# A change to a kernel

A Trainium2 kernel in Tile. Each change is traced through the code before it is run; then its result is given, and at the end why.

## The inputs

From the reference program:

~~~python
D_MODEL = 1024
BATCH = 1
SEQ = 2048
DEPTH = 1
MIX_WIDTH = D_MODEL
SSD_WIDTH = MIX_WIDTH // 2
SSD_HEADDIM = 64
SSD_HEADS = SSD_WIDTH // SSD_HEADDIM
SSD_GROUPS = 2
SSD_STATE = 128
SSD_CONV = 5
SSD_CHUNK = 128
RWKV_WIDTH = MIX_WIDTH - SSD_WIDTH
RWKV_HEADSIZE = 64
RWKV_HEADS = RWKV_WIDTH // RWKV_HEADSIZE
DECAY_LORA = 64
ICLR_LORA = 64
GATE_LORA = 128
D_FF = 4 * D_MODEL
ALPHA = float((2 * DEPTH) ** 0.25)
BETA = float((8 * DEPTH) ** -0.25)
LN_EPS = 1e-5
RMS_EPS = 1e-5
GN_EPS = 64e-5
SSD_XBC = SSD_WIDTH + 2 * SSD_GROUPS * SSD_STATE
SSD_COLS = SSD_WIDTH + SSD_XBC + 2 * SSD_HEADS
RWKV_COLS = 3 * RWKV_WIDTH + DECAY_LORA + ICLR_LORA + GATE_LORA
IN_COLS = SSD_COLS + RWKV_COLS
kernel_name = "hymba_ssd_rwkv7_deepnorm_encoder"
_first_inputs = setup_inputs
_narrow_inputs = setup_inputs
~~~

The reference program's inputs, by name, type and shape:

~~~text
x: float32 [1, 2048, 1024]
ln0_g: float32 [1024]
ln0_b: float32 [1024]
w_in: float32 [1, 1024, 3344]
conv_w: float32 [1, 5, 1024]
conv_b: float32 [1, 1024]
dt_bias: float32 [1, 2, 8]
a_log: float32 [1, 2, 8]
d_skip: float32 [1, 8]
ssd_norm_g: float32 [1, 512]
mu_rwkv: float32 [1, 1792]
w0: float32 [1, 2, 512]
w_up: float32 [1, 2, 64, 512]
a0: float32 [1, 2, 512]
a_up: float32 [1, 2, 64, 512]
g_up: float32 [1, 128, 512]
k_k: float32 [1, 512]
k_a: float32 [1, 512]
r_k: float32 [1, 8, 64]
lnx_g: float32 [1, 512]
lnx_b: float32 [1, 512]
w_out: float32 [1, 1024, 1024]
ln1_g: float32 [1, 1024]
ln1_b: float32 [1, 1024]
w_fc: float32 [1, 1024, 4096]
w_proj: float32 [1, 4096, 1024]
ln2_g: float32 [1, 1024]
ln2_b: float32 [1, 1024]
~~~

## The kernel

This version passes the check below. Parts that the changes do not touch are left out, as marked.

~~~python
from contextlib import ExitStack
import numpy as np
import concourse.bass as bass
import concourse.tile as tile
from concourse import mybir
from concourse._compat import with_exitstack
F32 = mybir.dt.float32
F32R = mybir.dt.float32r
AF = mybir.ActivationFunctionType
ALU = mybir.AluOpType
PSUM = bass.MemoryType.PSUM
DRAM = bass.MemoryType.DRAM
P = 128
T = 2048
D = 1024
NT = T // P
KC = D // P
NB = T // 512
DFF = 4096
UN = T // P
ALPHA = float(2 ** 0.25)
LN_EPS = 1e-5
RMS_EPS = 1e-5
GN_EPS = 64e-5
KAPPA = float(np.exp(np.float64(-0.5)))
_PP = {}
_n = 0
for _name, _w in (("convw", 40), ("convb", 8), ("mu", 14), ("w0", 8), ("a0", 8), ("k_k", 4), ("k_a", 4),
                  ("r_k", 4), ("lnx_g", 4), ("lnx_b", 4), ("ng", 4), ("dskip", 4)):
    _PP[_name] = _n
    _n += _w
NPP = _n
C_ID, C_MU, C_ML, C_MLX, C_ONE, C_BLK, C_HSEL, C_N = 0, 128, 256, 384, 512, 640, 768, 770
R_CEN, R_LMASK, R_OFF, R_HALF, R_I32, R_IDQ, R_N = 0, 128, 256, 320, 322, 354, 482
def _consts():
    c = np.zeros((P, C_N), np.float32)
    r = np.zeros((P, R_N), np.float32)
    i = np.arange(P)
    c[:, C_ID:C_ID + P] = np.eye(P)
    c[:, C_MU:C_MU + P] = i[:, None] <= i[None, :]
    c[:, C_ML:C_ML + P] = i[:, None] >= i[None, :]
    c[:, C_MLX:C_MLX + P] = i[:, None] < i[None, :]
    c[:, C_ONE:C_ONE + P] = 1.0
    same = (i[:, None] // 64) == (i[None, :] // 64)
    c[:, C_BLK:C_BLK + P] = same
    c[:, C_HSEL] = i < 64
    c[:, C_HSEL + 1] = i >= 64
    r[:, R_CEN:R_CEN + P] = np.eye(P) - same / 64.0
    s, t = i % 64, np.arange(64)
    r[:, R_LMASK:R_LMASK + 64] = s[:, None] < t[None, :]
    r[:, R_LMASK + 64:R_LMASK + 128] = s[:, None] <= t[None, :]
    r[:, R_OFF:R_OFF + 64] = (s[:, None] // 32 == t[None, :] // 32) & (s[:, None] % 32 < 16) & (t[None, :] % 32 >= 16)
    r[:, R_HALF:R_HALF + 2] = (i[:, None] // 16) % 2 == np.arange(2)[None, :]
    r[:, R_I32:R_I32 + 32] = i[:, None] % 32 == np.arange(32)[None, :]
    q = np.zeros((2, 64, 8, 16), np.float32)
    for s in range(16):
        q[s % 2, :, s // 2, s] = 1.0
    r[:, R_IDQ:R_IDQ + P] = q.reshape(P, P)
    return c, r
def _pack(a):
    pp = np.zeros((P, NPP), np.float32)
    def put(name, cols):
        pp[:, _PP[name]:_PP[name] + cols.shape[1]] = cols
    ch = lambda v: np.asarray(v).reshape(-1, P).T
    put("convw", np.asarray(a["conv_w"][0]).T.reshape(8, P, 5).transpose(1, 0, 2).reshape(P, 40))
    put("convb", ch(a["conv_b"][0]))
    put("mu", ch(a["mu_rwkv"][0]))
    put("w0", ch(a["w0"][0]))
    put("a0", ch(a["a0"][0]))
    for n in ("k_k", "k_a", "r_k", "lnx_g", "lnx_b"):
        put(n, ch(np.asarray(a[n][0]).reshape(-1)))
    put("ng", ch(a["ssd_norm_g"][0]))
    put("dskip", ch(np.repeat(np.asarray(a["d_skip"][0]), 64)))
    return pp
DMS = (1, 1, 1, 1)
DCS = (1, 1, 0, 1, 1, 0)
PN = 3
PCN = 1
PYN = 1
PGN = 2
PH = 0.3
ML = 0.5
IL = 0.0
KP = 0
DP = 0
PS = 0
IH = 0.4
RORD = (0, 4, 1, 5, 8, 2, 9, 6, 3, 7, 10, 11)
G0 = 2
EVB = {'u': 2, 'sg': 2, 'acc': 2, 'o': 4, 'ld': 3}
XB = 5
NS = 1
ES = 0
SS = 0
R0 = 1.0
R1 = 1.0
R2 = 1.0
OG = 1
FA = 19
FL = 0.4
FH = 1.0
CA = 1
TA = 1
L0 = 0
P0 = 0
HL = 2
CUTS = ([3, 6, 9, 12], [3, 6, 9, 12], [3, 6, 9, 12], [3, 6, 9, 12])
FB = 1
DM2 = (1, 1, 1, 0)
DC2 = (1, 1, 0, 1, 1, 0)
U2 = 17
FE = 1
B_G = 3
B_2 = 2
LR = 0.5
LD = 2
NZ = 2
PC = 0
PM = 0
PI = 0
PP_ = 0
RATE = 4.0
SR = 48.0
NU = 4
AH = 3
MG = 1
class K:
    pass
def setup(k, ctx, tc, I, out, dbg):
    nc = tc.nc
    k.tc, k.nc, k.I, k.out, k.dbg = tc, nc, I, out, dbg
    k.cp = ctx.enter_context(tc.tile_pool(name="consts", bufs=1))
    k.dr = ctx.enter_context(tc.tile_pool(name="scratch", bufs=1, space=DRAM))
    k.cst = k.cp.tile([P, C_N], F32, name="cst")
    nc.sync.dma_start(k.cst, I["consts"])
    k.pp = k.cp.tile([P, NPP], F32, name="pp")
    nc.sync.dma_start(k.pp, I["pp"])
    k.ident = k.cst[:, C_ID:C_ID + P]
    k.eps = k.cp.tile([P, 3], F32, name="eps")
    for j, e in enumerate((LN_EPS, 4.0 * RMS_EPS, GN_EPS)):
        nc.vector.memset(k.eps[:, j:j + 1], e)
    k.mu1 = k.cp.tile([P, 14], F32, name="mu1")
    k.muh = k.cp.tile([P, 14], F32, name="muh")
    mu = k.pp[:, _PP["mu"]:_PP["mu"] + 14]
    nc.vector.tensor_scalar(k.mu1, mu, -1.0, 1.0, ALU.mult, ALU.add)
    nc.vector.tensor_scalar(k.muh, mu, 0.5, None, ALU.mult)
    for name, w in (("convw", 48), ("w0", 16)):
        part = k.pp[:, _PP[name]:_PP[name] + w]
        nc.vector.tensor_scalar(part, part, 0.5, None, ALU.mult)
    k.kah = k.cp.tile([P, 4], F32, name="kah")
    nc.vector.tensor_scalar(k.kah, k.pp[:, _PP["k_a"]:_PP["k_a"] + 4], 0.5, None, ALU.mult)
    k.ka1 = k.cp.tile([P, 4], F32, name="ka1")
    nc.vector.tensor_scalar(k.ka1, k.kah, -1.0, 1.0, ALU.mult, ALU.add)
    k.kkh = k.cp.tile([P, 4], F32, name="kkh")
    nc.vector.tensor_scalar(k.kkh, k.pp[:, _PP["k_k"]:_PP["k_k"] + 4], 0.5, None, ALU.mult)
    k.dtraw = k.cp.tile([P, NT, 16], F32, name="dtraw")
    halo = k.cp.tile([P, 22, 4], F32, name="halo")
    k.halo = {kd: halo[:, j] for j, kd in enumerate([("conv", i) for i in range(8)] + [("rw", i) for i in range(14)])}
    k.hD = [k.dr.tile([P, D], F32, name=f"hD{i}") for i in range(NT)]
    k.xg = [k.dr.tile([4, P, T], F32, name=f"xg{g}") for g in range(2)]
    k.zg = [k.dr.tile([2, P, T], F32, name=f"zg{g}") for g in range(2)]
    k.ysD = [k.dr.tile([2, P, T], F32, name=f"ysD{g}") for g in range(2)]
    k.rk = [k.dr.tile([6, P, T], F32, name=f"rk{g}") for g in range(2)]
    k.bkD = [[k.dr.tile([4, P, T], F32, name=f"bk{g}{d}") for d in range(2)] for g in range(2)]
    k.loD = [k.dr.tile([P, T], F32, name=f"loD{i}") for i in range(2)]
    k.aD = [[k.dr.tile([2, P, T], F32, name=f"aD{g}{d}") for d in range(2)] for g in range(2)]
    k.eD = [[k.dr.tile([2, P, UN * 257], F32, name=f"eD{g}{d}") for d in range(2)] for g in range(2)]
    k.pend = k.cp.tile([P, 2, 2, 2, UN, 2], F32, name="pend")
    k.bD = [k.dr.tile([2, P, T], F32, name=f"bD{g}") for g in range(2)]
    k.gD = [k.dr.tile([2, P, T], F32, name=f"gD{g}") for g in range(2)]
    k.yaD = [k.dr.tile([4, P, T], F32, name=f"yaD{g}") for g in range(2)]
    k.sst = k.cp.tile([P, 2, NT], F32, name="sst")
    k.yS = [k.dr.tile([2, P, T], F32, name=f"yS{g}") for g in range(2)]
    k.yR = [k.dr.tile([2, P, T], F32, name=f"yR{g}") for g in range(2)]
    k.yD = [y[g][i] for y in (k.yS, k.yR) for g in range(2) for i in range(2)]
def ppc(k, name, j):
    c = _PP[name] + j
    return k.pp[:, c:c + 1]
def row_bcast(ap, n):
    return ap.rearrange("(o n) -> o n", o=1).broadcast_to([P, n])
def ln_stats(k, pool, x, eps):
    nc = k.nc
    st = pool.tile([P, 2, 6], F32, name="ln_st")
    for h in range(2):
        nc.vector.bn_stats(st[:, h], x[:, 512 * h:512 * h + 512])
    mv = pool.tile([P, 2], F32, name="ln_mv")
    nc.vector.bn_aggr(mv, st)
    sd = pool.tile([P, 1], F32, name="ln_sd")
    nc.scalar.activation(sd, mv[:, 1:2], AF.Sqrt, bias=eps)
    rs = pool.tile([P, 1], F32, name="ln_rs")
    nc.vector.reciprocal(rs, sd)
    return mv[:, 0:1], rs
def transpose_split(k, src, hi, lo, tok, eng=None):
    nc = k.nc
    for q in range(2):
        pt = k.bank(4, P)
        for j in range(4):
            c = 4 * q + j
            nc.tensor.transpose(pt[:, j], src[:, c * P:(c + 1) * P], k.ident)
        nc.scalar.copy(hi[:, 4 * q:4 * q + 4, tok:tok + P], pt)
        (eng or nc.vector).tensor_tensor(lo[:, 4 * q:4 * q + 4, tok:tok + P], pt, hi[:, 4 * q:4 * q + 4, tok:tok + P], ALU.subtract)
BASE = {"rw": 1552, "dt": 1536, "conv": 512, "z": 0}
class Projection:
    def __init__(self, k, wp, ev):
        self.k, self.wp, self.ev = k, wp, ev
    def weights(self, kind, i):
        k, nc, wp = self.k, self.k.nc, self.wp
        col = BASE[kind] + P * i
        wh = wp.tile([P, KC, P], F32R, name="wh")
        wl = wp.tile([P, KC, P], F32R, name="wl")
        for q in range(2):
            cs = slice(4 * q, 4 * q + 4)
            w = self.tile("ld")[:, :512].rearrange("p (c m) -> p c m", c=4)
            nc.sync.dma_start(w, k.I["w_in"][512 * q:512 * q + 512, col:col + P].rearrange("(c p) m -> p c m", p=P))
            nc.scalar.copy(wh[:, cs], w)
            nc.gpsimd.tensor_tensor(wl[:, cs], w, wh[:, cs], ALU.subtract)
        return wh, wl
    def matmuls(self, w, hh, hl):
        k, nc = self.k, self.k.nc
        wh, wl = w
        pt = k.psg.tile([P, 512], F32, name=k.psg_name)
        for c in range(KC):
            nc.tensor.matmul(pt, wh[:, c], hh[:, c], start=(c == 0), stop=False)
            nc.tensor.matmul(pt, wl[:, c], hh[:, c], start=False, stop=False)
            nc.tensor.matmul(pt, wh[:, c], hl[:, c], start=False, stop=(c == KC - 1))
            if c % 2:
                yield pt
    def tile(self, name):
        return self.ev.tile([P, 518], F32, name=name, bufs=EVB[name])
    def halo(self, kind, i, n, pt, left, right):
        k, nc = self.k, self.k.nc
        u = self.tile("u")
        edge = k.halo[kind, i]
        if n == 0:
            nc.vector.memset(u[:, 0:left], 0.0)
        else:
            nc.vector.tensor_copy(u[:, 0:left], edge[:, 0:left])
        if n == NB - 1:
            nc.vector.memset(u[:, left + 512:left + 512 + right], 0.0)
        nc.scalar.copy(u[:, left:left + 512], pt)
        if n < NB - 1:
            nc.vector.tensor_copy(edge[:, 0:left], u[:, 512:512 + left])
        return u
    def store(self, dst, n, lag, o):
        lo = 512 * n - lag
        hi = T if n == NB - 1 else 512 * n + 512 - lag
        s = max(0, -lo)
        self.k.nc.sync.dma_start(dst[:, max(lo, 0):hi], o[:, s:hi - lo])
    def evac(self, kind, i, n, pt):
        k, nc, tile, store = self.k, self.k.nc, self.tile, self.store
        if kind == "dt":
            u = tile("u")
            nc.scalar.copy(u[:, :512], pt)
            yield
            tp = k.bank(4, P)
            for j in range(4):
                nc.tensor.transpose(tp[:, j], u[:, j * P:(j + 1) * P], k.ident)
            nc.vector.tensor_copy(k.dtraw[:, 4 * n:4 * n + 4], tp[:, :, 0:16])
            return
        if kind == "z":
            s = tile("sg")
            nc.scalar.activation(s[:, :512], pt, AF.Tanh, scale=0.5)
            o = tile("o")
            nc.vector.scalar_tensor_tensor(o[:, :512], s[:, :512], 1.0, pt, ALU.add, ALU.mult)
            nc.sync.dma_start(k.zg[i // 2][i % 2, :, 512 * n:512 * n + 512], o[:, :512])
            return
        if kind == "conv":
            u = self.halo(kind, i, n, pt, 4, 2)
            N = 514 if n == NB - 1 else 512
            a = tile("acc")
            cw = _PP["convw"] + 5 * i
            nc.scalar.activation(a[:, :N], u[:, 0:N], AF.Identity, scale=k.pp[:, cw:cw + 1], bias=ppc(k, "convb", i))
            for j in range(1, 5):
                nc.vector.scalar_tensor_tensor(a[:, :N], u[:, j:j + N], k.pp[:, cw + j:cw + j + 1], a[:, :N], ALU.mult, ALU.add)
            s = tile("sg")
            nc.scalar.activation(s[:, :N], a[:, :N], AF.Tanh)
            o = tile("o")
            nc.vector.scalar_tensor_tensor(o[:, :N], s[:, :N], 1.0, a[:, :N], ALU.add, ALU.mult)
            g, j = (i // 2, i % 2) if i < 4 else (i % 2, i // 2)
            store(k.xg[g][j], n, 2, o)
            return
        q, p = i // 4, i % 4
        g, pr = p // 2, p % 2
        N = 513 if n == NB - 1 else 512
        lo = max(512 * n - 1, 0)
        c0, c1 = lo - 512 * n + 1, N
        def window(src):
            t = tile("ld")
            if c0:
                nc.gpsimd.memset(t[:, 0:c0], 0.0)
            nc.sync.dma_start(t[:, c0:c1], src[:, lo:lo + c1 - c0])
            return t
# ... lines 293 to 308 left out
            nc.scalar.activation(o[0:64, :N], o[0:64, :N], AF.Tanh)
        elif i == 13:
            nc.scalar.activation(o[:, :N], o[:, :N], AF.Tanh, scale=0.5)
            nc.gpsimd.tensor_scalar(o[:, :N], o[:, :N], 0.5, 0.5, ALU.mult, ALU.add)
        if i >= 12:
            store(k.loD[i - 12], n, 1, o)
            return
        dst = k.rk[g]
        if q != 1:
            store(dst[2 + q + pr], n, 1, o)
            if q == 2:
                b = tile("o")
                nc.gpsimd.tensor_tensor(b[:, :N], bon[:, :N], o[:, :N], ALU.mult)
                store(k.bD[g][pr], n, 1, b)
            return
        sq = tile("sg")
        nc.scalar.activation(sq[:, :N], o[:, :N], AF.Square, scale=ppc(k, "k_k", p))
        yield
        blocks = [(c, min(c + P, N)) for c in range(0, N, P)]
        st = k.bank(5, 2)
        for j, (b0, b1) in enumerate(blocks):
            nc.tensor.matmul(st[0:b1 - b0, j], sq[:, b0:b1], k.cst[:, C_HSEL:C_HSEL + 2], start=True, stop=True)
        ds = self.ev.tile([P, 5, 2], F32, name="ds")
        dx = tile("sg")[:, :512].rearrange("p (j h x) -> p j h x", j=4, h=2)
        kkd = tile("o")
        for j0, j1, w in ((0, 4, P), (4, len(blocks), 1)):
            if j0 == j1:
                continue
            rows = ds[0:w, j0:j1]
            nc.vector.tensor_scalar(rows, st[0:w, j0:j1], 1e-24, None, ALU.max)
            nc.vector.reciprocal(rows, rows)
            nc.scalar.copy(dx[0:w, 0:j1 - j0], rows.unsqueeze(3).broadcast_to([w, j1 - j0, 2, 64]))
            yield
            rb = k.bank(512)
            for j in range(j0, j1):
                c = (j - j0) * P
                nc.tensor.transpose(rb[:, c:c + w], dx[0:w, j - j0], k.ident[0:w, 0:w])
            W = (j1 - j0 - 1) * P + w
            cs = slice(P * j0, P * j0 + W)
            nc.vector.scalar_tensor_tensor(kkd[:, cs], o[:, cs], ppc(k, "k_k", p), rb[:, 0:W], ALU.mult, ALU.mult)
        store(dst[pr], n, 1, kkd)
        ks = []
        kh = tile("u")
        nc.scalar.activation(kh[:, :N], o[:, :N], AF.Copy, scale=k.kkh[:, p:p + 1])
        for d, av in enumerate(avs):
            bo = tile("o")
            nc.vector.scalar_tensor_tensor(bo[:, :N], av[:, :N], 1.0, kh[:, :N], ALU.add, ALU.mult)
            store(k.bkD[g][d][pr], n, 1, bo)
            kd = tile("acc")
            nc.scalar.activation(kd[:, :N], av[:, :N], AF.Identity, scale=k.kah[:, p:p + 1], bias=k.ka1[:, p:p + 1])
            nc.gpsimd.tensor_tensor(kd[:, :N], kd[:, :N], o[:, :N], ALU.mult)
            store(k.bkD[g][d][2 + pr], n, 1, kd)
            ks.append(kd)
        rw = window(dst[2 + pr])
        trk = tile("sg")
        nc.vector.tensor_tensor(trk[:, :N], ks[0][:, :N], ks[1][:, :N], ALU.add)
        nc.vector.scalar_tensor_tensor(trk[:, :N], rw[:, :N], ppc(k, "r_k", p), trk[:, :N], ALU.mult, ALU.mult)
        yield
        bo = tile("o")
        for a0, a1 in ((0, 512), (512, N)):
            if a0 < a1:
                bp = k.bank(512)
                nc.tensor.matmul(bp[:, :a1 - a0], k.cst[:, C_BLK:C_BLK + P], trk[:, a0:a1], start=True, stop=True)
                nc.scalar.copy(bo[:, a0:a1], bp[:, :a1 - a0])
        store(k.bD[g][pr], n, 1, bo)
def lora(k, lp, ev):
    nc, I = k.nc, k.I
    scan = lp.tile([P, 4, P], F32, name="scan")
    nc.gpsimd.memset(scan, 1.0)
    nc.gpsimd.memset(scan[:, :, 0:1], 0.0)
    scan = scan.rearrange("p u t -> p (u t)")
    def lora_weights(nm):
        raw = lp.tile([P, 4, 257], F32, name="et", bufs=2).rearrange("p u t -> p (u t)")[:, 0:1024].rearrange("p (d c) -> p d c", d=2)
        for q in range(2):
            nc.sync.dma_start(raw[64 * q:64 * q + 64], I[nm].rearrange("d r c -> r d c"))
        uh = lp.tile([P, 2, 512], F32R, name="uph")
        nc.scalar.copy(uh, raw)
        ul = lp.tile([P, 2, 512], F32R, name="upl")
        nc.vector.tensor_tensor(ul, raw, uh, ALU.subtract)
        return uh, ul
    def block(q, n, p, d, uh, ul, xr, bias):
        pt = k.pss.tile([P, 512], F32, name="ps")
        nc.tensor.matmul(pt, uh[:, d, P * p:P * p + P], xr, start=True, stop=False)
        nc.tensor.matmul(pt, ul[:, d, P * p:P * p + P], xr, start=False, stop=True)
        o = lp.tile([P, 512], F32, name="lo", bufs=2)
        nc.scalar.activation(o, pt, AF.Tanh, bias=ppc(k, bias, 4 * d + p), scale=0.5)
        g, pr = p // 2, p % 2
        if q:
            nc.sync.dma_start(k.aD[g][d][pr, :, 512 * n:512 * n + 512], o)
            return
        nc.gpsimd.tensor_scalar(o, o, 0.5, 0.5, ALU.mult, ALU.add)
        yield
        s0 = 4 * n if d == 0 else UN - 4 - 4 * n
        Ps = ev.tile([P, 518], F32, name="acc")[:, :512].rearrange("p (u t) -> p u t", u=4)
        nc.vector.tensor_tensor_scan(Ps.rearrange("p u t -> p (u t)"), scan, o if d == 0 else o[:, ::-1], 0.0, ALU.mult, ALU.add)
        Pm = lp.tile([P, 516], F32, name="pm", bufs=2).rearrange("p (u t) -> p u t", u=4)
        mid = Ps[:, :, 63:64]
        nc.gpsimd.tensor_tensor(Pm[:, :, 1:129], Ps, mid.broadcast_to([P, 4, P]), ALU.subtract)
        nc.vector.tensor_scalar(Pm[:, :, 0:1], mid, -1.0, None, ALU.mult)
        yield
        nc.vector.tensor_copy(k.pend[:, g, d, pr, s0:s0 + 4], Pm[:, :, 0:129:128])
        et = lp.tile([P, 4, 257], F32, name="et", bufs=2)
        nc.scalar.activation(et[:, :, 0:129], Pm, AF.Exp, scale=-KAPPA)
        nc.scalar.activation(et[:, :, 129:257], Pm[:, :, 1:129], AF.Exp, scale=KAPPA)
        nc.sync.dma_start(k.eD[g][d][pr, :, 257 * s0:257 * s0 + 1028], et.rearrange("p u t -> p (u t)"))
    held = []
    for q, (nm, bias) in enumerate((("w_up", "w0"), ("a_up", "a0"))):
        uh, ul = lora_weights(nm)
        def inputs(q, n):
            xf = lp.tile([P, 512], F32, name="lxf")
            for r in range(2):
                nc.sync.dma_start(xf[64 * r:64 * r + 64], k.loD[0][64 * q:64 * q + 64, 512 * n:512 * n + 512])
            return xf
        xf = inputs(q, 0)
        for n in range(NB):
            xr = lp.tile([P, 512], F32R, name="lxr")
            nc.scalar.copy(xr, xf)
            nc.vector.tensor_tensor(xr[64:P], xf[64:P], xr[64:P], ALU.subtract)
            if n + 1 < NB:
                xf = inputs(q, n + 1)
            for p in range(4):
                for d in range(2):
                    held.append(block(q, n, p, d, uh, ul, xr, bias))
                    for b in list(held):
                        if next(b, END) is END:
                            held.remove(b)
                    yield
    for b in held:
        for _ in b:
            pass
        yield
def phase_in(k):
    nc, tc, I = k.nc, k.tc, k.I
    with ExitStack() as ctx:
        hp = ctx.enter_context(tc.tile_pool(name="hT", bufs=1))
        wp = ctx.enter_context(tc.tile_pool(name="win", bufs=2))
        ev = ctx.enter_context(tc.tile_pool(name="evac", bufs=2))
        hh = [hp.tile([P, KC, 512], F32R, name=f"hh{n}") for n in range(NB)]
        hl = [hp.tile([P, KC, 512], F32R, name=f"hl{n}") for n in range(NB)]
        pj = Projection(k, wp, ev)
        def ln0(lp, g, b, t):
            x = lp.tile([P, D], F32, name="x", bufs=XB)
            nc.sync.dma_start(x, I["x"][t * P:(t + 1) * P, :])
            ln_apply(k, lp, x, [g], [b], k.eps[:, 0:1], (L0 >> t % 2) & 1)
            nc.sync.dma_start(k.hD[t], x)
            n = t // 4
            transpose_split(k, x, hh[n], hl[n], (t % 4) * P, nc.gpsimd if (P0 >> t % 2) & 1 else None)
        def project(tiles):
            ws, held = None, iter(())
            for j, (kd, i) in enumerate(tiles):
                w = ws or pj.weights(kd, i)
                ws = pj.weights(*tiles[j + 1]) if j + 1 < len(tiles) else None
                for n in range(NB):
                    for pt in pj.matmuls(w, hh[n], hl[n]):
                        next(held, None)
                        yield
                    for _ in held:
                        pass
                    held = pj.evac(kd, i, n, pt)
                    next(held, None)
            for _ in held:
                pass
        first = [("rw", 12), ("dt", 0), ("conv", 0)][:G0]
        early = [("conv", i) for i in (0, 1, 4, 6, 2, 3, 5, 7)[G0 - 2:]] + [("z", i) for i in range(NZ)]
        rest = [("z", i) for i in range(NZ, 4)] + [("rw", 13)] + [("rw", i) for i in RORD]
        with tc.tile_pool(name="ln0", bufs=2, side="right") as lp, tc.tile_pool(name="ln0c", bufs=1, side="right") as lc:
            g = lc.tile([P, D], F32, name="g0")
            b = lc.tile([P, D], F32, name="b0")
            ws = [pj.weights(*t) for t in first]
            nc.sync.dma_start(g, row_bcast(I["ln0_g"], D))
            nc.sync.dma_start(b, row_bcast(I["ln0_b"], D))
            for n in range(NB):
                for t in range(4 * n, 4 * n + 4):
                    ln0(lp, g, b, t)
                for (kd, i), w in zip(first, ws):
                    for pt in pj.matmuls(w, hh[n], hl[n]):
                        pass
                    for _ in pj.evac(kd, i, n, pt):
                        pass
        with tc.tile_pool(name="lora", bufs=1, side="right") as lp:
            lo = lora(k, lp, ev)
            credit = 0.0
            for _ in project(early):
                credit += LR
                while credit >= 1:
                    credit -= 1
                    next(lo, None)
            for _ in lo:
                pass
        k.ssd = ssd_pieces(k)
        credit = 0.0
        edge = True
        for _ in project(rest):
            credit += RATE
            while credit >= 1:
                credit -= 1
                edge = next(k.ssd, True)
        while not edge:
            edge = next(k.ssd, True)
def ssd_pieces(k):
    nc, tc, I = k.nc, k.tc, k.I
    cp_ctx = tc.tile_pool(name="ssd_c", bufs=1, side="right")
    cp = cp_ctx.__enter__()
    def bank(*shape):
        return k.pss.tile([P, *shape], F32, name="ps")
    def small(name):
        return cp.tile([P, NT, 16], F32, name=name)
    def vec(name, src):
        t = cp.tile([P, 16], F32, name=name)
        nc.sync.dma_start(t, row_bcast(src.rearrange("d h -> (d h)"), 16))
        return t
    bias, na = vec("dtb", I["dt_bias"]), vec("na", I["a_log"])
    nc.scalar.activation(na, na, AF.Exp)
    nc.vector.tensor_scalar(na, na, -1.0, None, ALU.mult)
    bc = lambda ap: ap.unsqueeze(1).broadcast_to([P, NT, 16])
    x, e, s, s2, q = (small(n) for n in ("xd0", "xd1", "xdt0", "xdt1", "t0"))
    nc.vector.tensor_tensor(x, k.dtraw, bc(bias), ALU.add)
    nc.vector.tensor_scalar(e, x, -1.0, None, ALU.mult)
    nc.vector.tensor_tensor(e, x, e, ALU.max)
    nc.scalar.activation(e, e, AF.Exp, scale=-1.0)
    nc.vector.tensor_scalar(s, e, 2.0, None, ALU.add)
    nc.vector.reciprocal(s, s)
    nc.vector.tensor_tensor(s, s, e, ALU.mult)
    nc.vector.tensor_tensor(s2, s, s, ALU.mult)
    nc.vector.tensor_scalar(q, s2, 1.0 / 13, None, ALU.mult)
    for j in (11, 9, 7, 5, 3):
        nc.vector.scalar_tensor_tensor(q, q, 1.0 / j, s2, ALU.add, ALU.mult)
    nc.vector.scalar_tensor_tensor(q, q, 1.0, s, ALU.add, ALU.mult)
    nc.vector.tensor_scalar(x, x, 0.0, None, ALU.max)
    dt = k.dtraw
    nc.vector.scalar_tensor_tensor(dt, q, 2.0, x, ALU.mult, ALU.add)
    da = small("xd0")
    nc.vector.tensor_tensor(da, dt, bc(na), ALU.mult)
    yield
    pa, pb, pc = (bank(NT, 16) for _ in range(3))
    nc.tensor.matmul(pa, k.cst[:, C_MU:C_MU + P], da, start=True, stop=True)
    nc.tensor.matmul(pb, k.cst[:, C_MLX:C_MLX + P], da, start=True, stop=True)
    nc.tensor.matmul(pc, k.cst[:, C_ONE:C_ONE + P], da, start=True, stop=True)
    xc, cf, dtot = (small(n) for n in ("xc", "cf", "dtot"))
    tot, e1, e2 = (small(n) for n in ("xd1", "xdt0", "xdt1"))
    nc.vector.tensor_copy(xc[:, :, 0:8], pa[:, :, 0:8])
    nc.vector.tensor_copy(xc[:, :, 8:16], pb[:, :, 8:16])
    nc.vector.tensor_copy(tot, pc)
    nc.scalar.activation(dtot, tot, AF.Exp)
    nc.vector.tensor_tensor(tot, tot, xc, ALU.subtract)
    nc.scalar.activation(e1, xc, AF.Exp)
    nc.scalar.activation(e2, tot, AF.Exp)
    fr = small("t0")
    for h, (u, v) in enumerate(((e2, e1), (e1, e2))):
        hs = slice(8 * h, 8 * h + 8)
        nc.vector.tensor_tensor(cf[:, :, hs], u[:, :, hs], dt[:, :, hs], ALU.mult)
        nc.vector.tensor_copy(fr[:, :, hs], v[:, :, hs])
    yield
    rows, frows = (k.dr.tile([2 * P, P], F32, name=n) for n in ("rows", "frows"))
    for src, dst in ((xc, rows), (fr, frows)):
        for hf in range(2):
            tp = bank(P)
            nc.tensor.transpose(tp, src[:, 8 * hf:8 * hf + 8, :], k.ident)
            rt = cp.tile([P, P], F32, name=f"sm{hf}")
            nc.scalar.copy(rt, tp)
            nc.sync.dma_start(dst[hf * P:(hf + 1) * P, :], rt)
    yield
    h4 = lambda ap: ap.rearrange("p (h x) -> p h x", h=4)
    hb = lambda ap: ap.unsqueeze(2).broadcast_to([P, 4, 64])
    chan = lambda ap: ap.rearrange("a p t -> p a t")
    S, held = {}, {}
    def load(g, d, s):
        c = s if d == 0 else NT - 1 - s
        j0 = 16 * c + 8 * d + 4 * g
        xs = cp.tile([P, 4, P], F32, name=f"xs{d}", bufs=2 if d == 0 else 1)
        nc.sync.dma_start(xs, chan(k.xg[g][:, :, P * c:P * c + P]))
        R = cp.tile([P, 4, P], F32, name=f"R{d}")
        nc.sync.dma_start(R, rows[j0:j0 + 4, :].unsqueeze(0).broadcast_to([P, 4, P]))
        held[d] = g, s, xs, R
    def visit(g, d, s):
        c = s if d == 0 else NT - 1 - s
        tok = slice(P * c, P * c + P)
        j0 = 8 * d + 4 * g
        col = slice(j0, j0 + 4)
        if d not in held:
            load(g, d, s)
            yield
        assert held[d][:2] == (g, s)
        xs, R = held[d][2:]
        if s >= NT // 2:
            yo = cp.tile([P, 2, P], F32, name=f"yo{d}")
            nc.sync.dma_start(yo, chan(k.ysD[g][:, :, tok]))
            z = cp.tile([P, 2, P], F32, name=f"zt{d}")
            nc.sync.dma_start(z, chan(k.zg[g][:, :, tok]))
        tr = bank(4, P)
        for i in range(3):
            nc.tensor.transpose(tr[:, i], xs[:, i], k.ident)
        sc = tr[:, 3]
        nc.tensor.matmul(sc, xs[:, 2], xs[:, 3], start=True, stop=True)
        E = R
        for h in range(4):
            nc.vector.tensor_scalar(E[:, h], E[:, h], xc[:, c, j0 + h:j0 + h + 1], 0.0, ALU.subtract, ALU.min if d == 0 else ALU.max)
        yield
        nc.scalar.activation(E, E, AF.Exp, scale=1.0 if d == 0 else -1.0)
        xtok = tr[:, 0:2].rearrange("p a x -> p (a x)")
        xdt = cp.tile([P, 256], F32, name=f"xdt{d}")
        nc.vector.tensor_tensor(h4(xdt), h4(xtok), hb(dt[:, c, col]), ALU.mult)
        if s < NT - 1:
            xd = cp.tile([P, 256], F32, name=f"xd{d}")
            nc.vector.tensor_tensor(h4(xd), h4(xtok), hb(cf[:, c, col]), ALU.mult)
            bt = cp.tile([P, P], F32, name=f"bt{d}")
            nc.scalar.copy(bt, tr[:, 2])
        yield
        sm = cp.tile([P, P], F32, name=f"sm{d}")
        m = k.cst[:, C_MU:C_MU + P] if d == 0 else k.cst[:, C_ML:C_ML + P]
        nc.vector.tensor_tensor(sm, sc, m, ALU.mult)
        F = cp.tile([P, 2, P], F32, name=f"F{d}")
        for hh in range(2):
            r0 = 16 * c + j0 + hh
            nc.sync.dma_start(F[64 * hh:64 * hh + 64], frows[r0:r0 + 3:2, :].unsqueeze(0).broadcast_to([64, 2, P]))
        yield
        (nc.vector if ES > d else nc.gpsimd).tensor_tensor(E, E, sm.unsqueeze(1).broadcast_to([P, 4, P]), ALU.mult)
        off, so = None, bank(4, P)
        if s:
            off = so[:, 0:2]
            for i in range(2):
                nc.tensor.matmul(off[:, i], S[d][:, P * i:P * i + P], xs[:, 3], start=True, stop=True)
        if s < NT - 1:
            sp = so[:, 2:4].rearrange("p a x -> p (a x)")
            nc.tensor.matmul(sp, bt, xd, start=True, stop=True)
        yield
        yp = bank(2, P)
        for h in range(4):
            nc.tensor.matmul(yp[64 * (h % 2):64 * (h % 2) + 64, h // 2], xdt[:, 64 * h:64 * h + 64], E[:, h], start=True, stop=True)
        if s == 0:
            S[d] = cp.tile([P, 256], F32, name=f"S{d}")
# ... lines 640 to 649 left out
        t = cp.tile([P, 2, P], F32, name=f"t{d}")
# ... lines 651 to 687 left out
DENSE, HELD, LAST, END = "dense", "held", "last", object()
def out_pieces(k):
    nc, tc, I = k.nc, k.tc, k.I
    with ExitStack() as ctx:
        cp = ctx.enter_context(tc.tile_pool(name="part_c", bufs=1, side="right"))
        wk = ctx.enter_context(tc.tile_pool(name="part_w", bufs=2, side="right"))
        def weights(c0):
            wh, wl = [cp.tile([P, 4, D], F32R, name=n) for n in ("woh", "wol")]
            def raw(i):
                w = wk.tile([P, 4, P], F32, name="yr").rearrange("p a t -> p (a t)")
                r = (c0 + i // 2) * P
                nc.sync.dma_start(w, I["w_out"][r:r + P, 512 * (i % 2):512 * (i % 2) + 512])
                return w
# ... lines 701 to 710 left out
        def load(t, ys, first):
            h = wk.tile([P, D], F32, name="h")
            nc.sync.dma_start(h, k.hD[t])
            yr = wk.tile([P, 4, P], F32, name="yr")
            for g in range(2):
                nc.sync.dma_start(yr[:, 2 * g:2 * g + 2], ys[g][:, :, P * t:P * t + P].rearrange("a p t -> p a t"))
            if first:
                rsb = wk.tile([P, 2, P], F32, name="rsb")
# ... lines 719 to 721 left out
            yh = wk.tile([P, 4, P], F32R, name="yh")
            nc.scalar.copy(yh, yr)
            yl = wk.tile([P, 4, P], F32R, name="yl")
            nc.gpsimd.tensor_tensor(yl, yr, yh, ALU.subtract)
            return t, h, yh, yl
        def products(ops, first, rows=None):
            (wh, wl), (t, h, yh, yl) = k.wo, ops
            for hf in range(2):
                hs = slice(512 * hf, 512 * hf + 512)
                pt = k.psg.tile([P, 512], F32, name=k.psg_name)
# ... lines 732 to 745 left out
        def gates(blocks):
            raw = wk.tile([P, D], F32, name="h")
            nc.sync.dma_start(raw[:, :512], I["g_up"])
            gh, gl = (cp.tile([P, 512], F32R, name=n) for n in ("gh", "gl"))
            nc.scalar.copy(gh, raw[:, :512])
            nc.vector.tensor_tensor(gl, raw[:, :512], gh, ALU.subtract)
            def inputs(n):
                x = wk.tile([P, 4, P], F32, name="yr")
                nc.sync.dma_start(x.rearrange("p a t -> p (a t)"), k.loD[1][:, 512 * n:512 * n + 512])
                xh = wk.tile([P, 4, P], F32R, name="yh")
                nc.scalar.copy(xh, x)
                xl = wk.tile([P, 4, P], F32R, name="yl")
                nc.gpsimd.tensor_tensor(xl, x, xh, ALU.subtract)
                return xh, xl
            ops = inputs(blocks[0])
            for n in blocks:
                nxt = inputs(blocks[1]) if n == blocks[0] else None
                xh, xl = (x.rearrange("p a t -> p (a t)") for x in ops)
                for g in range(2):
                    o = wk.tile([P, D], F32, name="h")
                    for pr in range(2):
                        cs = slice(P * (2 * g + pr), P * (2 * g + pr) + P)
                        pt = k.psg.tile([P, 512], F32, name=k.psg_name)
# ... lines 769 to 780 left out
        rt = wk.tile([2 * NT, P], F32, name="rt", bufs=1)
        nc.scalar.copy(rt, tp[0:2 * NT])
        rsD = k.dr.tile([2, NT, P], F32, name="rsD")
# ... lines 784 to 800 left out
        for n, parts in (("ln1_g", (("gh", 512), ("gl", 512))), ("ln1_b", (("b1", 512), ("rsb", 256), ("rsb", 256)))):
            row, c = [], 0
            for tag, w in parts:
                r = (wk if tag == "rsb" else cp).tile([P, w], F32, name=tag)
# ... lines 805 to 826 left out
def phase_rwkv(k):
    nc, tc, I = k.nc, k.tc, k.I
    with ExitStack() as ctx:
        lg = ctx.enter_context(tc.tile_pool(name="rw_lg", bufs=NU))
        ld = ctx.enter_context(tc.tile_pool(name="rw_ld", bufs=LD))
        cp = ctx.enter_context(tc.tile_pool(name="rw_c", bufs=1))
        wk = ctx.enter_context(tc.tile_pool(name="rw_wk", bufs=1))
        sm = ctx.enter_context(tc.tile_pool(name="rw_sm", bufs=2))
        rc = cp.tile([P, R_N], F32, name="rc")
        nc.sync.dma_start(rc, I["rconsts"])
        idq = rc[:, R_IDQ:R_IDQ + P].rearrange("p (m t) -> p m t", m=8)
        NM = [cp.tile([P, 2, 2, 2, 64], F32, name=f"nm{i}") for i in range(NU)]
        for t in NM:
            nc.gpsimd.memset(t, 0.0)
        dtab = cp.tile([P, 8, UN], F32, name="dtab")
# ... lines 842 to 845 left out
        CH, k.ch = k.psc.tile([P, 2, 2, 2, 64], F32, name="ch"), 0
# ... lines 847 to 849 left out
        KR, RA, BKT, ZV, AT, AD, NI, ZZ, FIN = {}, {}, {}, {}, {}, {}, {}, {}, {}
        def dram(ap, offset, *dims):
            return bass.AP(tensor=ap.tensor, offset=ap.offset + offset, ap=[list(d) for d in dims])
        def c2(ap):
            return ap.rearrange("p (c t) -> p c t", c=2)
        def pairs(ap):
            return ap.rearrange("a p t -> p a t")
        def windows(E, pr):
            ap = E[:, pr]
            return bass.AP(tensor=ap.tensor, offset=ap.offset, ap=[list(ap.ap[0]), [64, 2], [1, 2], [1, 64]])
        KE = nc.gpsimd if KP else nc.vector
        DE = nc.gpsimd.tensor_copy if DP else nc.scalar.copy
        def prep(u):
            pg, s = u % 2, u // 2
            kr = KR[u] = lg.tile([P, 2, 2, 2, 3, 64], F32, name="kr")
            ra = RA[u] = lg.tile([P, 2, 2, 2, 2, 64], F32, name="ra")
            bkt = BKT[u] = lg.tile([P, 2, 2, 2, 2, 64], F32, name="bkt")
            zv = ZV[u] = lg.tile([P, 2, 2, 2, 2, 64], F32, name="zv")
            at = AT[u] = sm.tile([P, 2, 2, 2, 64], F32, name="at", bufs=AH - MG + 1)
# ... lines 869 to 871 left out
            for d in range(2):
# ... lines 873 to 875 left out
                rk = ld.tile([P, 6, P], F32, name="rk")
                nc.sync.dma_start(rk, pairs(k.rk[pg][:, :, tok]))
                bk0 = ld.tile([P, 4, P], F32, name="bk0")
                nc.sync.dma_start(bk0, pairs(k.bkD[pg][d][:, :, tok]))
                E = ld.tile([P, 2, 257], F32, name="E")
# ... lines 881 to 883 left out
                bk = wk.tile([P, 2, 2, 3, 64], F32, name="bk", bufs=2)
# ... lines 885 to 892 left out
                gps = [k.ps.tile([P, 2, 2, 2, 64], F32, name="ps") for h in range(2)]
# ... lines 894 to 905 left out
                tps = [k.ps.tile([P, 2, 2, 64], F32, name="ps") for h in range(2)]
# ... lines 907 to 914 left out
                if d:
                    vs = wk.tile([P, 2, P], F32, name="vrev")
                    nc.scalar.copy(vs, rk[:, 4:6, ::-1])
                tp = k.ps.tile([P, 2, P], F32, name="ps")
# ... lines 919 to 924 left out
            ad = AD[u] = k.dr.tile([64 * 1040], F32, name="ad", bufs=4)
            for h in range(2):
                nc.sync.dma_start(dram(ad, 33280 * h, [64, 64], [4160, 8], [1, 64]), at[hsl(h)].rearrange("p d r c t -> p (d r c) t"))
        def inverse(u):
            la = sm.tile([P, 16, 16], F32, name="la")
            for q in range(2):
                nc.sync.dma_start(la[64 * q:64 * q + 64], dram(AD[u], 0, [1040, 64], [64, 16], [1, 16]))
            ln = sm.tile([P, 8, 16], F32, name="ln")
            eng = nc.gpsimd
            eng.tensor_copy(ln, idq)
            tmp = sm.tile([P, 40], F32, name="ltmp")
# ... lines 936 to 941 left out
            nd = k.dr.tile([64, 8, 2, 16], F32, name="nd", bufs=4)
            for q in range(2):
                nc.sync.dma_start(nd[:, :, q], ln[64 * q:64 * q + 64])
            ni = NI[u] = sm.tile([P, 8, 16], F32, name="ni")
            for h in range(2):
                nc.sync.dma_start(ni[hsl(h)], dram(nd, 8192 * h, [16, 64], [1024, 8], [1, 16]))
        def dense(ins, n):
            k.credit += n * (R0 if k.u < 1 else R1 if k.u < 18 else R2)
            with tc.issue_after(ins.ins):
                while k.credit >= 1:
                    p = next(k.fill, END) if next(k.ssd, END) is END else END
                    if p is END or p is HELD:
                        k.credit = min(k.credit, 1.0)
                        return
                    k.credit -= p is DENSE
        def merge(u):
# ... lines 958 to 960 left out
            ao = sm.tile([P, 8, 64], F32, name="ao", bufs=1)
            nc.vector.tensor_tensor(ao, ats, rc[:, R_OFF:R_OFF + 64].unsqueeze(1).broadcast_to([P, 8, 64]), ALU.mult)
            dd = sm.tile([P, 8, 2, 16], F32, name="dd", bufs=1)
# ... lines 964 to 966 left out
            n0 = sm.tile([P, 8, 32], F32, name="n0", bufs=1)
            nc.vector.transpose(n0, dd)
            ip = k.psi.tile([P, 2, 8, 32], F32, name="ip")
# ... lines 970 to 975 left out
            t1 = sm.tile([P, 8, 32], F32, name="t1", bufs=1)
# ... lines 977 to 982 left out
            n0 = sm.tile([P, 8, 32], F32, name="n0", bufs=1)
# ... lines 984 to 987 left out
            ip = k.psi.tile([P, 2, 8, 32], F32, name="ip")
# ... lines 989 to 995 left out
            t1 = sm.tile([P, 8, 32], F32, name="t1", bufs=1)
# ... lines 997 to 1005 left out
        def chain(u):
# ... lines 1007 to 1009 left out
            if s == 0:
                ZZ[pg] = sm.tile([P, 2, 2, 64], F32, name=f"zz{pg}")
                nc.gpsimd.memset(ZZ[pg], 0.0)
            pairs_of = [(pr, d, h) for pr in range(2) for d in range(2) for h in range(2)]
            def product(lhs, rhs):
                k.ch ^= 1
                out = CH[:, k.ch]
                for pr, d, h in pairs_of:
                    mm = nc.tensor.matmul(out[hsl(h), d, pr], lhs(d, pr, h), rhs(d, pr, h), start=True, stop=True)
                return out, mm
            yp = k.psy.tile([P, 2, 2, 2, 64], F32, name="yp")
            for c in range(2):
                yield
                rp, mm = product(lambda d, pr, h: kr[:, d, pr, c, 2 * h], lambda d, pr, h: zv[:, d, pr, c, h])
                rs = sm.tile([P, 2, 2, 64], F32, name="rs")
# ... lines 1025 to 1037 left out
                if not (last and c):
                    zp, mm = product(lambda d, pr, h: bkt[:, d, pr, c, h], lambda d, pr, h: zv[:, d, pr, c, h])
                    zz = ZZ[pg]
                    zn = ZZ[pg] = sm.tile([P, 2, 2, 64], F32, name=f"zz{pg}")
# ... lines 1042 to 1045 left out
                    else:
                        zt = sm.tile([P, 2, 2, 64], F32, name="zt")
# ... lines 1048 to 1061 left out
            for d in range(2):
# ... lines 1063 to 1066 left out
                ya = sm.tile([P, 2, P], F32, name="ye")
# ... lines 1068 to 1071 left out
        def finish(u):
            pg, fin = u % 2, FIN.pop(u)
            fin = [(nat, sm.tile([P, 2, P], F32, name="ya")) for nat in fin]
            for nat, ya in fin:
                yo = sm.tile([P, 4, P], F32, name="yo")
# ... lines 1077 to 1080 left out
            for nat, ya in fin:
                cp_ = k.ps.tile([P, 2, P], F32, name="ps")
                nc.tensor.matmul(cp_, rc[:, R_CEN:R_CEN + P], ya, start=True, stop=True)
                (nc.scalar.copy if CA else nc.vector.tensor_copy)(ya, cp_)
                sq = wk.tile([P, 2, P], F32, name="sq")
                nc.scalar.activation(sq, cp_, AF.Square)
                yield
                vp = k.ps.tile([P, 2, P], F32, name="ps")
                nc.tensor.matmul(vp, k.cst[:, C_BLK:C_BLK + P], sq, start=True, stop=True)
                yield
                sd = sm.tile([P, 2, P], F32, name="sd")
# ... lines 1092 to 1095 left out
            for (nat, ya), sd in zip(fin, sds):
                tok = slice(P * nat, P * nat + P)
                bon = wk.tile([P, 2, P], F32, name="bon2")
                nc.sync.dma_start(bon, pairs(k.bD[pg][:, :, tok]))
                gate = wk.tile([P, 2, P], F32, name="gate")
# ... lines 1101 to 1111 left out
                o = wk.tile([P, 2, P], F32, name="o")
# ... lines 1113 to 1115 left out
        def step(g, pri):
            if pri:
                with tc.high_priority(offset=pri):
                    return next(g, END)
            return next(g, END)
# ... lines 1121 to 1137 left out
        U = 2 * UN
# ... lines 1139 to 1157 left out
def ln_apply(k, pool, x, g, b, eps, spread=False):
    nc = k.nc
    mean, rs = ln_stats(k, pool, x, eps)
    if spread:
        sh = pool.tile([P, 1], F32, name="ln_sh")
# ... lines 1163 to 1175 left out
def load_rows(k, pool, names):
    out = []
    for n in names:
        t = pool.tile([P, D], F32, name="row_" + n[-1])
        k.nc.sync.dma_start(t, row_bcast(k.I[n], D))
        out.append([t])
    return out
ORDER = (1, 6, 7, 5, 2, 4, 3)
DOWN = (1, 6, 7, 5, 2, 3, 4)
def sums_a(eng, a, new):
    for i in (5, 6, 3):
        a[i] = new(i)
    eng.tensor_tensor(a[5], a[7], a[4], ALU.add)
    eng.tensor_tensor(a[6], a[5], a[1], ALU.subtract)
    eng.tensor_tensor(a[7], a[1], a[7], ALU.subtract)
    eng.tensor_tensor(a[3], a[2], a[6], ALU.subtract)
def sums_b(eng, b, new):
    for i in (5, 6, 4):
        b[i] = new(i)
    eng.tensor_tensor(b[5], b[7], b[1], ALU.subtract)
    eng.tensor_tensor(b[6], b[3], b[5], ALU.subtract)
    eng.tensor_tensor(b[7], b[3], b[7], ALU.subtract)
    eng.tensor_tensor(b[4], b[6], b[2], ALU.subtract)
def phase_mlp(k):
    nc, tc, I = k.nc, k.tc, k.I
    blocks = [list(range(4, 12)), [0, 1, 2, 3, 12, 13, 14, 15]]
    NP = DFF // P // 2
    NG = NP // 2
    uD = [[k.dr.tile([P, 7, 2, 512], F32, name=f"uD{b}_{g}") for g in range(NG)] for b in range(2)]
    pD = [k.dr.tile([P, 7, 2, 512], F32, name=f"pD{g}") for g in range(NG)]
    hD = {i: k.dr.tile([P, 4, 512], F32, name=f"hT{i}") for i in ORDER}
    def split(hi, lo, x):
        nc.scalar.copy(hi, x)
        nc.vector.tensor_tensor(lo, x, hi, ALU.subtract)
    with ExitStack() as ctx:
        xp = ctx.enter_context(tc.tile_pool(name="mlp_x", bufs=1, reuse_waits="tile"))
        hh, hl = {}, {}
        for i in range(1, 8):
            xp.tile([P, 512], F32, name=f"sc{i}")
        def scratch(i):
            return xp.tile([P, 512], F32, name=f"sc{i}")
        def hprep(b, i):
            s = {}
            for t, slots in ((blocks[b][i], (1, 2)), (blocks[b][4 + i], (7, 3))):
                h = xp.tile([P, D], F32, name="h", bufs=2)
# ... lines 1221 to 1236 left out
        def operand(j):
            hh[j] = xp.tile([P, 4, 512], F32R, name=f"hh{j}")
            hl[j] = xp.tile([P, 4, 512], F32R, name=f"hl{j}")
        ahead = {}
        def hahead():
            ahead[1] = [xp.tile([P, D], F32, name="h", bufs=2) for _ in range(2)]
            ahead[6] = [scratch(i) for i in (1, 2, 3, 4)]
            for j, parts in ahead.items():
                n = 4 // len(parts)
                for m, x in enumerate(parts):
                    nc.sync.dma_start(x.rearrange("p (c t) -> p c t", c=n), hD[j][:, n * m:n * m + n])
        def hload(j):
            operand(j)
            if j in ahead:
                n = 4 // len(ahead[j])
                for m, x in enumerate(ahead[j]):
                    split(hh[j][:, n * m:n * m + n], hl[j][:, n * m:n * m + n], x.rearrange("p (c t) -> p c t", c=n))
                return
            lo = hl[j].bitcast(F32)
            nc.sync.dma_start(lo, hD[j])
            nc.scalar.copy(hh[j], lo)
            (nc.gpsimd if j in (5, 4) else nc.vector).tensor_tensor(hl[j], lo, hh[j], ALU.subtract)
# ... lines 1259 to 1265 left out
        def wtile(i):
            return wp.tile([P, 512], F32, name=f"wa{i}")
        def wraw(q, new=wtile):
            a = {}
            for i, hf, f in ((1, 0, 0), (7, 0, 1), (4, 1, 1), (2, 1, 0)):
                a[i] = new(i)
                c0 = P * (2 * q + f)
                nc.sync.dma_start(a[i].rearrange("p (c m) -> p c m", c=4),
                                  I["w_fc"][512 * hf:512 * hf + 512, c0:c0 + P].rearrange("(c p) m -> p c m", p=P))
            sums_a(nc.gpsimd, a, new)
            return a
# ... lines 1277 to 1279 left out
        wp = ctx.enter_context(tc.tile_pool(name="mlp_w", bufs=1, reuse_waits="tile"))
        def wsplit(a, i):
            hi, lo = (wp.tile([P, 4, P], F32R, name=f"{n}{i}") for n in ("wh", "wl"))
            split(hi, lo, a[i].rearrange("p (c m) -> p c m", c=4))
            return hi, lo
        def pprep(g, r):
            s = {}
            for i, f, hf in ((1, 0, 0), (7, 0, 1), (2, 1, 0), (3, 1, 1)):
                s[i] = scratch(i)
                r0 = P * (4 * g + 2 * r + f)
                nc.sync.dma_start(s[i], I["w_proj"][r0:r0 + P, 512 * hf:512 * hf + 512])
            sums_b(nc.gpsimd, s, scratch)
            for i in ORDER:
                nc.sync.dma_start(pD[g][:, i - 1, r], s[i])
        def up(b, q, w, after, between):
            u, c = {}, {}
            def post(i, pt):
                if i == 1:
                    u["x"] = wp.tile([P, 512], F32, name="ux")
                    nc.scalar.copy(u["x"], pt)
                elif i == 6:
                    u["1"] = wp.tile([P, 512], F32, name="u1")
                    nc.vector.tensor_tensor(u["1"], u["x"], pt, ALU.add)
                elif i == 7:
                    u["2"] = wp.tile([P, 512], F32, name="u2")
                    nc.vector.tensor_tensor(u["2"], u["1"], pt, ALU.add)
                else:
                    s, x, op = {2: (1, None, None), 3: (7, "1", ALU.add), 4: (2, "2", ALU.subtract), 5: (4, "2", ALU.add)}[i]
                    a = c[s] = wp.tile([P, 512], F32, name=f"ua{s}")
# ... lines 1309 to 1315 left out
            for i in ORDER:
                if i in (2, 3):
                    pt = banks[1 if i == 2 else 5]
                else:
                    pt = banks[i] = k.ps.tile([P, 512], F32, name="ps")
# ... lines 1321 to 1327 left out
            sums_a(nc.vector, c, lambda i: wp.tile([P, 512], F32, name=f"ua{i}"))
# ... lines 1329 to 1336 left out
            def after(i):
                if a:
                    nw[i] = wsplit(a, i)
            def between(i):
                if b == 0 and q == NP - 1:
                    hload(i)
# ... lines 1343 to 1351 left out
    with ExitStack() as ctx:
        wk = ctx.enter_context(tc.tile_pool(name="mlp_d", bufs=4, reuse_waits="tile"))
        ap_ = ctx.enter_context(tc.tile_pool(name="mlp_acc", bufs=1, reuse_waits="tile"))
        steps = [(b, i, g) for b in range(2) for i in DOWN for g in range(NG)]
        def load(b, i, g):
            out = []
            for src, eng, names in ((uD[b][g], nc.vector, ("uh", "ul")), (pD[g], nc.gpsimd, ("ph", "pl"))):
                hi, lo = (wk.tile([P, 2, 512], F32R, name=n) for n in names)
                x = lo.bitcast(F32)
                nc.sync.dma_start(x, src[:, i - 1])
                nc.scalar.copy(hi, x)
                eng.tensor_tensor(lo, x, hi, ALU.subtract)
                out += [hi, lo]
            return out
# ... lines 1366 to 1368 left out
        def residual(b):
            for t in blocks[b]:
                y[t] = ap_.tile([P, D], F32, name="y", bufs=NT)
                nc.sync.dma_start(y[t], k.hD[t])
                nc.scalar.mul(y[t], y[t], ALPHA)
        def take(b, i, j, pt):
            t1, t2 = blocks[b][j], blocks[b][4 + j]
            add = lambda eng, t, c, x, op=ALU.add: eng.tensor_tensor(y[t][:, c * 512:c * 512 + 512], y[t][:, c * 512:c * 512 + 512], x, op)
            if i == 1:
                u[j] = ap_.tile([P, 512], F32, name=f"u{j}")
# ... lines 1379 to 1398 left out
        def finish(t, spread):
            ln_apply(k, wk, y[t], *rows, k.eps[:, 0:1], spread)
            nc.sync.dma_start(k.out[t * P:(t + 1) * P, :], y[t])
        for n, (b, i, g) in enumerate(steps):
# ... lines 1403 to 1408 left out
            if g == 0:
                banks = [k.ps.tile([P, 512], F32, name="ps") if j < 3 else k.bank(512) for j in range(4)]
# ... lines 1411 to 1417 left out
def body(ctx, tc, I, out, dbg=None, upto=99):
    k = K()
    setup(k, ctx, tc, I, out, dbg)
    def pool(name, bufs):
        return c1.enter_context(tc.tile_pool(name=name, bufs=bufs, space=PSUM))
    def use(p, name):
        k.bank = lambda *shape: p.tile([P, *shape], F32, name=name)
# ... lines 1425 to 1452 left out
def kernel_body(ctx: ExitStack, tc: tile.TileContext, ins, out):
    body(ctx, tc, ins, out)
_INS = ["x", "ln0_g", "ln0_b", "w_in", "dt_bias", "a_log", "w_up", "a_up", "g_up", "w_out",
        "ln1_g", "ln1_b", "w_fc", "w_proj", "ln2_g", "ln2_b"]
def kernel(**inputs):
# ... lines 1458 to 1467 left out
    for name, a in host.items():
        a = np.ascontiguousarray(a)
        arrays[f"in_{name}_dram"] = a
        aps[name] = nc.dram_tensor(f"in_{name}_dram", a.shape, mybir.dt.from_np(a.dtype), kind="ExternalInput").ap()
    out = nc.dram_tensor("out_0_dram", (T, D), F32, kind="ExternalOutput").ap()
# ... lines 1473 to 1477 left out
~~~

## The check

Each version is built for the chip and then run in the instruction-level simulator with its race detector on. The run must end, and the outputs must be finite and agree with the reference within bounds. A version can fail by a data race, a semaphore race, a deadlock, NaN or inf, wrong values, a read of memory that it has not written, or a refusal by the build. The simulator fills memory that was never written with NaN and refuses most reads of bytes that still belong to an earlier tile. Tile gives a tile its slot at its first write; tiles of one tag take their slots in the order in which the code first writes them, while other ready work may be reordered; a deadlock over slots is found when the kernel is built.

## Change 1, to the kernel above

~~~diff
--- before.py
+++ after.py
@@ -469,8 +469,9 @@
             for _ in held:
                 pass
         first = [("rw", 12), ("dt", 0), ("conv", 0)][:G0]
-        early = [("conv", i) for i in (0, 1, 4, 6, 2, 3, 5, 7)[G0 - 2:]] + [("z", i) for i in range(NZ)]
-        rest = [("z", i) for i in range(NZ, 4)] + [("rw", 13)] + [("rw", i) for i in RORD]
+        early = [t for a, b in zip((0, 1, 4, 6), range(4)) for t in (("conv", a), ("z", b))]
+        rest = [t for a, b in zip((2, 3, 5, 7), (13, 0, 1, 2)) for t in (("conv", a), ("rw", b))]
+        rest += [("rw", i) for i in RORD if i > 2]
         with tc.tile_pool(name="ln0", bufs=2, side="right") as lp, tc.tile_pool(name="ln0c", bufs=1, side="right") as lc:
             g = lc.tile([P, D], F32, name="g0")
             b = lc.tile([P, D], F32, name="b0")
~~~

### Trace

1. The single hunk rewrites two Python lists; no buffer, tag, shape, pool or semaphore line changes.
   - `early` was conv 0,1,4,6,2,3,5,7 and z 0,1. It becomes conv0, z0, conv1, z1, conv4, z2, conv6, z3.
   - `rest` was z2, z3, rw13 and RORD. It becomes conv2, rw13, conv3, rw0, conv5, rw1, conv7, rw2, followed by rw 4,5,8,9,6,3,7,10,11.
   - The tensors whose writing moves are `k.xg`, `k.zg`, `k.loD[1]` and `k.rk`.

2. Is every tile still projected once? Conv: 0,1,4,6 and 2,3,5,7, all eight. Z: 0 to 3. Rw: 12 in `first`, then 13,0,1,2, then RORD filtered by `i > 2`, which gives 4,5,8,9,6,3,7,10,11. All 14 are present. `weights` and `halo` are keyed by kind and index, so no name is missing.

3. Does the rw order hold? A q=1 tile reads `window(dst[2 + pr])`, stored by the q=0 tile of the same p. The pairs 0 before 4, 1 before 5, 2 before 6 and 3 before 7 all hold. A q=2 tile multiplies by `bon`; its load is left out, but the only printed writer of `k.bD` before it is the q=1 tile. The pairs 4 before 8, 5 before 9, 6 before 10 and 7 before 11 hold. The `avs` inputs come from `aD`, which `for _ in lo: pass` finishes before `rest`. These reads are covered.

4. Does lora still fit? `early` now has 8 tiles of 4 blocks with 4 yields each, 128 yields, so LR=0.5 gives 64 `next(lo)` calls. The remainder is drained by the loop. Its input `loD[0]` comes from rw12 in `first`. The shared `acc` tag (2 slots) is taken by conv and by `block` in code order, as a smaller mix than before. No unreleased holder appears in the printed lines.

5. Which xg planes does each conv write? `g, j = (i // 2, i % 2) if i < 4 else (i % 2, i // 2)`. Conv 0 and 1 write xg[0] planes 0 and 1; conv4 writes xg[0][2]; conv6 writes xg[0][3]. So group 0 is complete after `early`. Conv 2 and 3 write xg[1] planes 0 and 1; conv5 writes xg[1][2]; conv7 writes xg[1][3]. All of group 1 is now written inside `rest`. The z tiles are all done in `early`, so zg is safe.

6. Who reads xg[1] meanwhile? `k.ssd = ssd_pieces(k)` starts before `project(rest)`, and each project yield buys RATE = 4.0 pieces. `load` does `nc.sync.dma_start(xs, chan(k.xg[g][:, :, P * c:P * c + P]))`, which takes all four planes of one chunk.

7. When is conv7 stored? It is entry 6 of `rest`. Six tiles at 16 yields make 96, and its block 0 is evacuated after 4 more. By that point 100 × 4 = 400 pieces have been asked for. Block 3, which chunk 15 needs (d=1, s=0), follows after 112 yields, or 448 pieces. Conv5, entry 4, is stored from about piece 272.

8. When does ssd reach g=1? The state `S[d]` and `held[d]` are kept by d alone, so a direction must end group 0 before group 1. Group 0 is 2 × 16 = 32 visits. The preamble has 3 yields. A visit's printed part has four yields, plus one when nothing is held; the tail of `visit` and the driver are left out. At 6 to 8 yields a visit, group 0 takes about 195 to 260 pieces; advancing both directions per piece would halve that. Only about 14 yields per visit would move the d=1 read past piece 448.

9. What does that early read return? At piece 260, about yield 65, conv2 and conv3 have been stored, conv5 has only begun and conv7 not at all. Dependencies follow code order, so the load is not held for a later store; the later store is merely ordered after the load. The bytes of `xg1` planes 2 and 3 were therefore never written and hold NaN. No race arises, since the pair is ordered, only the wrong way round.

10. Where does it show? `xs[:, 2]` enters the `tr` transposes, and `xs[:, 2]` and `xs[:, 3]` enter the `sc` matmul, and then `sm` by a multiply with the mask. Unless a check stops it first, NaN survives the multiply and reaches yS[1] and the output. `xg1` is already written through conv2, so the build has no tile lacking a write to refuse.

11. Weighing: rw order, z and lora close. The group 1 load ahead of conv5 and conv7 is the only fault found, and it rests on the unseen driver not delaying group 1 by some 400 pieces. The forecast is NaN met on the way, with a report as an unwritten read the nearest alternative.

Verdict before the run: it produces NaN or inf (chance of passing: 14 in 100).

### Result

The version produced NaN or inf.

~~~text
NonfiniteError: xg1_99 has 32768 nan elements, 50%
~~~

## Trying a fix

Step 9 found this. `xg1_99` is `k.xg[1]`; `load` takes 4 × 128 × 128 = 65536 elements, so 32768 at 50% fits planes 2 and 3, which conv5 and conv7 write. All group 1 conv stores must precede `k.ssd`; moving those pairs into `early` keeps the interleaving.

~~~diff
--- before.py
+++ after.py
@@ -470,7 +470,7 @@
                 pass
         first = [("rw", 12), ("dt", 0), ("conv", 0)][:G0]
-        early = [t for a, b in zip((0, 1, 4, 6), range(4)) for t in (("conv", a), ("z", b))]
-        rest = [t for a, b in zip((2, 3, 5, 7), (13, 0, 1, 2)) for t in (("conv", a), ("rw", b))]
-        rest += [("rw", i) for i in RORD if i > 2]
+        mates = [("z", i) for i in range(4)] + [("rw", i) for i in (13, 0, 1, 2)]
+        early = [t for a, b in zip((0, 1, 4, 6, 2, 3, 5, 7), mates) for t in (("conv", a), b)]
+        rest = [("rw", i) for i in RORD if i > 2]
         with tc.tile_pool(name="ln0", bufs=2, side="right") as lp, tc.tile_pool(name="ln0c", bufs=1, side="right") as lc:
             g = lc.tile([P, D], F32, name="g0")
~~~

Every conv and z tile is stored before `ssd_pieces` starts. The moved tiles rw 13, 0, 1 and 2 likely need nothing from lora, since printed uses of `avs` belong to q=1. `rest` shrinks to 9 tiles, 144 yields and 576 pieces, so some ssd work may pass into `phase_rwkv`, where `dense` also advances `k.ssd`. That handover and the left-out rw lines are the main risks; a pass is likely. Chance of passing: 82 in 100.

The patched version passed the check.

The pass confirms that storing all eight conv tiles before `ssd_pieces` starts removes the unwritten read; the patched version was not run on a chip. It cures the fault by code order and keeps each conv paired, but gives up the overlap of group 1's convs with ssd. "must precede `k.ssd`" is too strong: each chunk's stores need only precede its load. The forecast guessed at left-out rw lines and the handover.

## Why change 1 failed

Tile tracks dependencies in the order in which the code traces the accesses: a read sees only the stores traced before it. Before the change the order itself gave the protection, since every conv stood in `first` or `early`, ahead of `k.ssd = ssd_pieces(k)`. The patched lists restore that, whatever `RATE` is. A chip would be harmed too: the load would take whatever DRAM held.

The trace in hindsight. Steps 7 to 9 decided it, and the reported 50% agrees with step 9's "planes 2 and 3". The counts 100, 112, 272, 400 and 448 recompute correctly. Step 1's list of moved tensors is too short: rw4 goes from entry 4 of `rest` to entry 8, and with the tiles after it moves the writing of `k.bkD` and `k.bD`. The omission does no harm, since step 3 checks the order of those tiles. Step 8 rested on the left-out tail of `visit` and driver; its 195 to 260 was an estimate. The result narrows it: the load came by piece 272 if it was for chunk 0, by 320 if for chunk 15. Step 10's path to `yS[1]` was not shown, since the message names `xg1` itself. Which direction read first stays open. No run showed a second fault.

To carry over. When a change reorders producers that run interleaved with a rate-driven consumer, convert the point of each store into consumer pieces and compare it with the consumer's first read of the same bytes, plane by plane and chunk by chunk, since nothing holds a read for a store traced later.
